# Transformer block with two feed-forward halves, dilated attention, convolution and gated mixing

A Trainium2 kernel in raw Bass, and a series of changes to it. Each change is traced through the code, then its result is given.

The kernel streams 220 weight slabs through two buffers: sync loads a slab, the pool splits it into `w_hi` and `w_lo`, and the tensor engine takes three products per tile into the eight banks of `ps`. The scalar engine does activations, rounding copies and many of the stores and reloads, while the vector engine scales, merges and adds. In the part shown in detail, sixteen side-gate products (`hu`) overlap the row statistics, the merge of the attention slots, and the pool's centring and summing of squares of the convolution output. After it come three sets of sixteen products, counted by `ya_ready`, `yc_ready` and `wo_ready`, which pass through the banks in the order of `projection_banks` or plainly. Counting semaphores alone order the engines: each writer of a bank or buffer waits for the count that its last reader gives, or for one that comes after it.

## The inputs

The reference program's inputs, by name, type and shape:

~~~text
x: float32 [1, 1024, 1024]
ffn1_norm: float32 [1, 1024]
ffn1_w_gate: float32 [1, 1024, 2816]
ffn1_w_up: float32 [1, 1024, 2816]
ffn1_w_down: float32 [1, 2816, 1024]
mix_norm: float32 [1, 1024]
w_in: float32 [1, 1024, 8704]
conv_dw_kernel: float32 [1, 31, 1024]
conv_dw_bias: float32 [1, 1024]
conv_ln_gain: float32 [1, 1024]
conv_ln_bias: float32 [1, 1024]
conv_w_out: float32 [1, 1024, 1024]
attn_w_out: float32 [1, 512, 1024]
w_o: float32 [1, 1024, 1024]
ffn2_norm: float32 [1, 1024]
ffn2_w_gate: float32 [1, 1024, 2816]
ffn2_w_up: float32 [1, 1024, 2816]
ffn2_w_down: float32 [1, 2816, 1024]
final_norm: float32 [1024]
~~~

## The kernel

This version passes the check below. Parts that the changes do not touch are left out, as marked.

~~~python
from contextlib import ExitStack
import numpy as np
import concourse.bass as bass
from concourse import mybir
F32 = mybir.dt.float32
F32R = mybir.dt.float32r
ALU = mybir.AluOpType
ACT = mybir.ActivationFunctionType
AXX = mybir.AxisListType.X
P = 128
SEQ = 1024
D_MODEL = 1024
KT = D_MODEL // P
HALF = 512
D_FF = 2816
CHUNKS = D_FF // (2 * P)
TAPS = 31
PAD = TAPS - 1
ZROW = PAD + SEQ
SLOTS = 4
GROUPS = 3
DILATION = (1, 4, 16)
SCALE = float(P) ** -0.5
EPS = 1e-6
MASKED = 1e30
NBLK = SEQ // P
PAIRS = NBLK // 2
FFN_SLABS = 6 * CHUNKS
A_SLABS = 2 * KT
B_UNITS = 22
SLAB_A = FFN_SLABS
SLAB_B = SLAB_A + A_SLABS
SLAB_C = SLAB_B + 2 * B_UNITS
SLAB_D = SLAB_C + KT
SLAB_E = SLAB_D + 4
SLAB_F = SLAB_E + KT
SLAB_G = SLAB_F + KT
N_SLABS = SLAB_G + FFN_SLABS
V_NORM1, V_MIX, V_NORM2, V_FINAL, V_LNG, V_LNB, V_DWB = range(0, 56, 8)
V_TAPS = 56
N_VEC = V_TAPS + KT * TAPS
C_IDENT, C_MEAN = 0, P
N_CONST = 2 * P
N_SLOPES = SLOTS * GROUPS
N_DIST = 512 + 256
def build_block(nc, w_slabs, x_in, vecs, consts, slopes_in, dists, out):
    x_kept = nc.dram_tensor("x_kept", (KT, P, SEQ), F32, kind="Internal").ap()
    o_kept = nc.dram_tensor("o_kept", (SLOTS, GROUPS, P, SEQ), F32, kind="Internal").ap()
    factors_kept = nc.dram_tensor("factors_kept", (SLOTS, GROUPS, SEQ), F32, kind="Internal").ap()
    gates_kept = nc.dram_tensor("gates_kept", (2 * KT, P, SEQ), F32, kind="Internal").ap()
    with ExitStack() as ctx:
        def alloc(name, shape, dt=F32, scope=ctx):
            return scope.enter_context(nc.sbuf_tensor(name, shape, dt))
        def sem(name):
            return ctx.enter_context(nc.semaphore(name))
# ... lines 56 to 91 left out
                a_hi = alloc("a_hi", [P, SLOTS, SEQ], F32R, scope=merging)
                a_lo = alloc("a_lo", [P, SLOTS, SEQ], F32R, scope=merging)
                m_rows = alloc("m_rows", [P, GROUPS, SEQ], scope=merging)
                d_rows = alloc("d_rows", [P, GROUPS, SEQ], scope=merging)
                y_mean = alloc("y_mean", [P, SEQ], scope=merging)
        x_t = alloc("x_t", [P, KT, SEQ])
        with ExitStack() as ffn:
            f_hi = alloc("f_hi", [P, 2, SEQ], F32R, scope=ffn)
            f_lo = alloc("f_lo", [P, 2, SEQ], F32R, scope=ffn)
        with ExitStack() as mixed:
            alloc("gap", [P, KT * (ZROW - SEQ) + 16], scope=mixed)
            mx_hi = alloc("mx_hi", [P, KT, SEQ], F32R, scope=mixed)
            mx_lo = alloc("mx_lo", [P, KT, SEQ], F32R, scope=mixed)
        dist_full = dist[:, 0:512]
        dist_diag = dist[:, 512:768].rearrange("p (a k) -> p a k", a=2)
        o_after = d_rows[:, :, :].rearrange("p g (r t) -> p r g t", r=2)
        factor_back = m_rows[:, :, :].rearrange("p g (r t) -> p r g t", r=2)
        y_square = zbuf[:, KT, 0:SEQ].rearrange("p (h t) -> p h t", h=2)
        ps = ctx.enter_context(nc.psum_tensor("ps", [P, 8, HALF], F32))
        def bank(b):
            return ps[:, b, :]
        projection_banks = (4, 5, 0, 1, 2, 3, 6, 7)
        def projection_bank(i):
            return bank(projection_banks[i % 8])
        slab_loaded = [sem(f"slab_loaded{i}") for i in range(2)]
        slab_rounded, slab_split, slab_used = sem("slab_rounded"), sem("slab_split"), sem("slab_used")
        one_made = sem("one_made")
        vec_loaded, const_loaded, slopes_loaded, dist_loaded = (
            sem("vec_loaded"), sem("const_loaded"), sem("slopes_loaded"), sem("dist_loaded"))
        x_loaded = [[sem(f"x_loaded{d}_{h}") for h in range(2)] for d in range(KT)]
        x_back = [sem(f"x_back{d}") for d in range(KT)]
        x_stored = sem("x_stored")
        gate_ready, gate_scaled, gate_act, gate_weighted = (
            sem("gate_ready"), sem("gate_scaled"), sem("gate_act"), sem("gate_weighted"))
        up_ready, gated, f_rounded, f_ready = (
            sem("up_ready"), sem("gated"), sem("f_rounded"), sem("f_ready"))
        down_ready, down_added = sem("down_ready"), sem("down_added")
        prep_scaled, prep_rounded, prep_ready = sem("prep_scaled"), sem("prep_rounded"), sem("prep_ready")
        squared, square_added = sem("squared"), sem("square_added")
        mean_ready, mean_shifted, root_ready, rstd_ready = (
            sem("mean_ready"), sem("mean_shifted"), sem("root_ready"), sem("rstd_ready"))
        conv_step, ysum_added = sem("conv_step"), sem("ysum_added")
        proj_ready, proj_used = sem("proj_ready"), sem("proj_used")
        side_act = sem("side_act")
        side_stored = [sem(f"side_stored{h}") for h in range(2)]
# ... lines 137 to 160 left out
        def tokens(h):
            return slice(h * HALF, (h + 1) * HALF)
        def down_tile(i):
            return 4 * (i // 8) + i % 4, i // 4 % 2
        def tile_major(i):
            return i // 2, i % 2
        def o_back(n):
            return o_ahead[n][:, 0:GROUPS] if n < 2 else o_after[:, n % 2]
        def half_major(i):
            return i % KT, i // KT
        def split_natural(ap, dil, h):
            return ap.rearrange("p (i r) -> p r i", r=dil) if dil > 1 else ap
        def split_permuted(ap, dil, h):
            if dil == 1:
                return ap[:, tokens(h)]
            n = HALF // dil
            return ap.rearrange("p (r i) -> p r i", r=dil)[:, :, h * n:(h + 1) * n]
        def pair_in_natural(ap, dil, j):
            if dil == 1:
                return ap[:, 2 * P * j:2 * P * (j + 1)]
            n = 2 * P * dil // SEQ
            v = ap.rearrange("p (i r) -> p r i", r=dil)
            return v[:, n * j:n * (j + 1), :]
        def pair_psum(ap, dil):
            n = 2 * P * dil // SEQ
            return ap.rearrange("p (r i) -> p r i", r=n) if dil > 1 else ap
        def has_prev(g, b):
            return (b > 0, b % 2 == 1, False)[g]
        def pair_span(g, j, x):
            if g == 2:
                return x.rearrange("p (a k) -> p a k", a=2)[:, :, P:2 * P]
            return x if has_prev(g, 2 * j) else x[:, P:512]
        block = ctx.enter_context(nc.Block())
        @block.sync
        def _(sp):
# ... lines 196 to 200 left out
            with sp.Fori(1, N_SLABS // 2) as it:
                for i in range(2):
                    sp.wait_ge(slab_split, it * 2 + (i - 1))
                    sp.dma_start(raw[:, i], w_slabs[it * 2 + i]).then_inc(slab_loaded[i], 16)
            for i in range(16):
                d, h = half_major(i)
# ... lines 207 to 210 left out
        def _(pool):
            nc.gpsimd.memset(one[:, :], 1.0).then_inc(one_made, 1)
            pool.wait_ge(one_made, 1)
            def split(it, i):
                pool.wait_ge(slab_loaded[i], it * 16 + 16)
                nc.gpsimd.tensor_tensor(w_hi[i][:, :], raw[:, i], one[:, :].to_broadcast([P, 1024]), ALU.mult).then_inc(slab_rounded, 1)
                pool.wait_ge(slab_rounded, it * 2 + (i + 1))
                nc.gpsimd.tensor_tensor(w_lo[i][:, :], raw[:, i], w_hi[i][:, :].bitcast(F32),
                                        ALU.subtract).then_inc(slab_split, 1)
            for i in range(2):
                split(0, i)
            def split_next(it, i):
                pool.wait_ge(slab_used, it * 2 + i)
                split(it, i)
            def centre(i):
                d, h = tile_major(i)
                pool.wait_ge(mean_saved, h + 1)
                nc.gpsimd.tensor_tensor(zbuf[:, d, tokens(h)], zbuf[:, d, tokens(h)], y_mean[:, tokens(h)],
                                        ALU.subtract).then_inc(centred, 1)
            def add_ysquare(i):
                d, h = tile_major(i)
                pool.wait_ge(ysquared, i + 1)
                if d == 0:
                    nc.gpsimd.tensor_copy(acc[:, tokens(h)], y_square[:, h]).then_inc(ysquare_added, 1)
                else:
                    pool.wait_ge(ysquare_added, i - 1)
                    nc.gpsimd.tensor_tensor(acc[:, tokens(h)], acc[:, tokens(h)], y_square[:, h],
                                            ALU.add).then_inc(ysquare_added, 1)
            with pool.Fori(1, SLAB_C // 2) as it:
                for i in range(2):
                    split_next(it, i)
            sums_before = (0, 0, 2, 5, 7, 8, 10, 12, 14, 17, 17)
            for n in range(10):
                split_next(SLAB_C // 2 + n // 2, n % 2)
                for i in range(sums_before[n], sums_before[n + 1]):
                    if i < 16:
                        centre(i)
                    if 1 <= i <= 16:
                        add_ysquare(i - 1)
            with pool.Fori(SLAB_D // 2 + 1, N_SLABS // 2) as it:
                for i in range(2):
                    split_next(it, i)
        @block.tensor
        def _(pe):
            def products(dst, slot, cols, moving, done, opens_slab=False, before=None):
                last = len(cols) - 1
                for k, (c, (m_hi, m_lo)) in enumerate(zip(cols, moving)):
                    if before is not None:
                        before(k)
                    first = pe.matmul(dst, w_hi[slot][:, c], m_hi, start=(k == 0), stop=False)
                    if opens_slab and k == 0:
                        first.then_inc(slab_used, 1)
                    pe.matmul(dst, w_hi[slot][:, c], m_lo, start=False, stop=False)
                    end = pe.matmul(dst, w_lo[slot][:, c], m_hi, start=False, stop=(k == last))
                end.then_inc(done, 1)
            def model_products(dst, slot, h, done, a=h_hi, b=h_lo, before=None):
                products(dst, slot, [slice(k * P, (k + 1) * P) for k in range(KT)],
                         [(a[:, k, tokens(h)], b[:, k, tokens(h)]) for k in range(KT)],
                         done, opens_slab=(h == 0), before=before)
            def tiles_made(made, n, where, h):
                count = {where(i): n + i + 1 for i in range(16)}
                return lambda k: pe.wait_ge(made, count[k, h])
            def statistics(n, src_ready, banks=(6, 7), done=mean_ready):
                pe.wait_ge(const_loaded, 16)
                pe.wait_ge(src_ready, n)
                for h in range(2):
                    pe.matmul(bank(banks[h]), mean_ones, acc[:, tokens(h)],
                              start=True, stop=True).then_inc(done, 1)
            def gated_chunk(c, slab, free, after_two=None, making=None):
                for f in range(2):
                    for w, done in enumerate((gate_ready, up_ready)):
                        for h in range(2):
                            if h == 0:
                                pe.wait_ge(slab_split, slab + (2 * f + w + 1))
                            free(4 * f + 2 * w + h)
                            model_products(bank(4 * f + 2 * w + h), w, h, done,
                                           before=making(h) if making and f + w == 0 else None)
                    if f == 0 and after_two is not None:
                        after_two()
# ... lines 290 to 305 left out
            def first_free(sem_before, count, b, n):
                if b >= 6:
                    pe.wait_ge(mean_shifted, 2 * n + b - 5)
                elif sem_before is not None:
                    pe.wait_ge(sem_before, count + b)
# ... lines 311 to 314 left out
            def first_statistics(sem_before, count, n):
                pe.wait_ge(sem_before, count)
                statistics(n, square_added)
# ... lines 318 to 324 left out
            def proj_half(b, u, h):
                hu = 2 * u + h
                if h == 0:
                    pe.wait_ge(slab_split, b * B_UNITS + (SLAB_B + u + 1))
                if hu > 3:
                    pe.wait_ge(proj_used, b * 44 + (hu - 3))
                else:
                    pe.wait_ge(gate_scaled if hu < 2 else gated, 4 * (CHUNKS + 3) + hu % 2 + 1)
                if hu == 3:
                    pe.wait_ge(proj_used, b * 43 + 1)
                model_products(bank(hu % 4), u % 2, h, proj_ready)
            def attend(b, m, p):
# ... lines 337 to 361 left out
                if p < PAIRS:
                    pe.wait_ge(proj_used, b * 44 + (6 * m + 4))
                    if 4 * m + p:
                        pe.wait_ge(s_made, a4 + p)
# ... lines 366 to 373 left out
                if p < 2:
                    pe.wait_ge(proj_used, b * 44 + (6 * m + 6))
                    if 2 * m + p:
                        pe.wait_ge(v_ready, a2 + p)
# ... lines 378 to 381 left out
            with pe.Fori(0, 2) as b:
                for hu in range(2 * B_UNITS):
# ... lines 384 to 387 left out
                    if 6 <= hu < 42:
                        attend(b, hu // 6 - 1, hu % 6)
                pe.wait_ge(proj_used, b * 44 + 43)
            def stat_rows(i):
                src = (m_stat, d_stat)[i // 3]
                if i == 1:
                    pe.wait_ge(mean_saved, 2)
                if i > 1:
                    pe.wait_ge(rows_ready, i - 1)
                for blk in range(NBLK):
                    last = pe.transpose(ps[0:SLOTS, 4 + i % 2 * 2 + blk // 4, (blk % 4) * P:(blk % 4 + 1) * P],
                                        src[:, :, i % 3, blk], ident)
                last.then_inc(rows_turned, 1)
            for hu in range(2 * KT):
                if hu % 2 == 0:
                    pe.wait_ge(slab_split, SLAB_C + hu // 2 + 1)
                if hu < 4:
                    pe.wait_ge(proj_used, 88 + hu - 3)
                elif hu < 6:
                    pe.wait_ge(rows_ready, 5)
                else:
                    pe.wait_ge(proj_used, 88 + hu - 5)
                model_products(bank(hu % 6), hu // 2 % 2, hu % 2, proj_ready)
                if hu == 0:
                    pe.wait_ge(o_saved, 48)
                    statistics(KT + 1, ysum_added, (6, 7), ymean_ready)
                    stat_rows(0)
                if hu == 1:
                    stat_rows(1)
                    stat_rows(2)
                if hu == 2:
                    stat_rows(3)
                    stat_rows(4)
                    stat_rows(5)
            pe.wait_ge(slab_split, SLAB_D + 1)
            for k in range(SLOTS):
                for i in range(4):
                    d, h = tile_major(i)
                    c = slice(k * 256 + d * P, k * 256 + (d + 1) * P)
                    if k == 0:
                        pe.wait_ge(proj_used, 99 + i)
                    if d == 0:
                        pe.wait_ge(a_ready, 2 * k + h + 1)
                    first = pe.matmul(projection_bank(i), w_hi[0][:, c], a_hi[:, k, tokens(h)], start=(k == 0), stop=False)
                    if k == 0 and i == 0:
                        first.then_inc(slab_used, 1)
                    pe.matmul(projection_bank(i), w_hi[0][:, c], a_lo[:, k, tokens(h)], start=False, stop=False)
                    end = pe.matmul(projection_bank(i), w_lo[0][:, c], a_hi[:, k, tokens(h)],
                                    start=False, stop=(k == SLOTS - 1))
                    if k == SLOTS - 1:
                        end.then_inc(ya_ready, 1)
                if k == 1:
                    pe.wait_ge(rows_ready, 6)
                    statistics(16, ysquare_added)
            for i in range(4, 16):
                d, h = tile_major(i)
                if i % 4 == 0:
                    pe.wait_ge(slab_split, SLAB_D + i // 4 + 1)
                if i < 6:
                    pe.wait_ge(proj_used, 99 + i)
                elif i < 8:
                    pe.wait_ge(mean_shifted, 6)
                else:
                    pe.wait_ge(ya_used, i - 7)
                products(projection_bank(i), i // 4 % 2,
                         [slice(k * 256 + (d % 2) * P, k * 256 + (d % 2 + 1) * P) for k in range(SLOTS)],
                         [(a_hi[:, k, tokens(h)], a_lo[:, k, tokens(h)]) for k in range(SLOTS)],
                         ya_ready, opens_slab=(i % 4 == 0))
            for i in range(16):
                if i % 2 == 0:
                    pe.wait_ge(slab_split, SLAB_E + i // 2 + 1)
                if i < 8:
                    pe.wait_ge(ya_used, i + 9)
                else:
                    pe.wait_ge(yc_gated, i - 7)
                model_products(projection_bank(i), i // 2 % 2, i % 2, yc_ready,
                               before=tiles_made(norm_ready, 0, tile_major, i) if i < 2 else None)
            for i in range(16):
                if i % 2 == 0:
                    pe.wait_ge(slab_split, SLAB_F + i // 2 + 1)
                if i < 8:
                    pe.wait_ge(yc_gated, 9 + projection_banks.index(i))
                else:
                    pe.wait_ge(wo_added, i - 7)
                model_products(bank(i % 8), i // 2 % 2, i % 2, wo_ready, mx_hi, mx_lo,
                               before=tiles_made(mx_ready, 0, tile_major, i) if i < 2 else None)
            ffn_chunk(CHUNKS + 4, CHUNKS, SLAB_G, lambda b: first_free(wo_added, 9, b, 3),
                      lambda: first_statistics(wo_added, 16, 48),
                      lambda h: tiles_made(prep_ready, 32, tile_major, h))
            with pe.Fori(CHUNKS + 1, 2 * CHUNKS) as c:
                ffn_chunk(c + 4, c, c * 6 + (SLAB_G - 6 * CHUNKS),
                          lambda b: pe.wait_ge(down_added, c * 16 + (b - 7)))
            pe.wait_ge(down_added, 32 * CHUNKS)
            pe.wait_ge(square_added, 64)
            for blk in range(NBLK):
                last = pe.matmul(ps[:, 6, blk:blk + 1], acc[:, blk * P:(blk + 1) * P], mean_ones[:, 0:1],
                                 start=True, stop=True)
            last.then_inc(mean_ready, 1)
            pe.wait_ge(rstd_ready, 9)
            for blk in range(NBLK):
                last = pe.matmul(ps[:, blk // 4, (blk % 4) * P:(blk % 4 + 1) * P],
                                 tok_rstd[:, blk:blk + 1].to_broadcast([P, P]), ident, start=True, stop=True)
                if blk % 4 == 3:
                    last.then_inc(rstd_spread, 1)
        @block.scalar
        def _(act):
            act.dma_start(vec[:, :], vecs).then_inc(vec_loaded, 16)
            for d in range(KT):
                act.dma_start(x_t[:, d, tokens(0)], x_in[d][:, tokens(0)]).then_inc(x_loaded[d][0], 16)
            def prep(n, where, squares=False):
                for i in range(16):
                    d, h = where(i)
                    act.wait_ge(prep_scaled, 16 * n + i + 1)
                    nc.scalar.activation(h_hi[:, d, tokens(h)], hid[:, i % 2], ACT.Copy).then_inc(prep_rounded, 1)
                    if n == 1 and h == 1:
                        act.dma_start(x_kept[d], x_t[:, d]).then_inc(x_stored, 16)
                    if squares:
                        square(n, i, where)
            def square(n, i, where):
                d, h = where(i)
                if i >= 2:
                    act.wait_ge(square_added, 16 * n + i - 1)
                nc.scalar.activation(gbuf[:, i % 2], x_t[:, d, tokens(h)], ACT.Square).then_inc(squared, 1)
            def squares(n, where):
                for i in range(16):
                    square(n, i, where)
            def root(n, dst=rstd):
                for h in range(2):
                    act.wait_ge(mean_shifted, 2 * n + h + 1)
                    nc.scalar.activation(dst[:, tokens(h)], dst[:, tokens(h)], ACT.Sqrt).then_inc(root_ready, 1)
            def gate(c, f, func):
                for h in range(2):
                    act.wait_ge(gate_scaled, c * 4 + (2 * f + h + 1))
                    nc.scalar.activation(gbuf[:, h], gbuf[:, h], func).then_inc(gate_act, 1)
            def ffn_chunk(c):
                for f in range(2):
                    gate(c, f, ACT.Silu)
                    for h in range(2):
                        act.wait_ge(gated, c * 4 + (2 * f + h + 1))
                        nc.scalar.activation(f_hi[:, f, tokens(h)], hid[:, h], ACT.Copy).then_inc(f_rounded, 1)
            prep(0, half_major)
            squares(0, half_major)
# ... lines 530 to 542 left out
            def side_gate(n, tile, h):
                nc.scalar.activation(gbuf[:, h], gbuf[:, h], ACT.Sigmoid).then_inc(side_act, 1)
                act.wait_ge(side_act, n)
                act.dma_start(gates_kept[tile][:, tokens(h)], gbuf[:, h]).then_inc(side_stored[h], 16)
            def attend(b, m, p):
                g = m % GROUPS
# ... lines 549 to 577 left out
            with act.Fori(0, 2) as b:
                for hu in range(6, 2 * B_UNITS):
                    if hu >= 36:
                        i = hu - 36
                        act.wait_ge(proj_used, b * 44 + (hu + 1))
                        side_gate(b * 8 + (i + 1), b * 4 + i // 2, i % 2)
                    if hu < 42:
                        attend(b, hu // 6 - 1, hu % 6)
                act.wait_ge(o_stored, b * 96 + 96)
            def side(i):
                act.wait_ge(proj_used, 89 + i)
                side_gate(17 + i, KT + i // 2, i % 2)
            def rows(i):
                dst, dil = (m_rows, d_rows)[i // 3][0:SLOTS, i % 3, :], DILATION[i % 3]
                act.wait_ge(rows_turned, i + 1)
                for h in range(2):
                    src = ps[0:SLOTS, 4 + i % 2 * 2 + h, :]
                    if dil == 1:
                        view = dst[:, tokens(h)]
                    else:
                        view = dst.rearrange("p (i r) -> p r i", r=dil)[:, h * dil // 2:(h + 1) * dil // 2, :]
                        src = src.rearrange("p (r i) -> p r i", r=dil // 2)
                    last = nc.scalar.activation(view, src, ACT.Copy)
                last.then_inc(rows_ready, 1)
            def ysquare(i):
                d, h = tile_major(i)
                act.wait_ge(centred, i + 1)
                if i >= 2:
                    act.wait_ge(ysquare_added, i - 1)
                nc.scalar.activation(y_square[:, h], zbuf[:, d, tokens(h)], ACT.Square).then_inc(ysquared, 1)
            def ysquares(first, end):
                for i in range(first, end):
                    ysquare(i)
            def merge(n):
                s, h = tile_major(n)
                act.wait_ge(merged, n + 1)
                nc.scalar.activation(a_hi[:, s, tokens(h)], o_back(n)[:, 0], ACT.Copy).then_inc(a_rounded, 1)
            def load_o(n):
                s, h = tile_major(n)
                act.dma_start(o_back(n), o_kept[s].rearrange("g e t -> e g t")[:, :, tokens(h)])\
                   .then_inc(o_back_loaded[n % 4], 16)
            def load_factors(n):
                s, h = tile_major(n)
                act.dma_start(factor_back[:, n % 2],
                              factors_kept[s:s + 1, :, tokens(h)].to_broadcast([P, GROUPS, HALF]))\
                   .then_inc(factor_loaded[n % 2], 16)
            side(0)
            for h in range(2):
                act.wait_ge(ymean_ready, h + 1)
                nc.scalar.activation(y_mean[:, tokens(h)], bank(6 + h), ACT.Copy).then_inc(mean_saved, 1)
            rows(0)
            side(1)
# ... lines 630 to 642 left out
            ysquares(3, 4)
            act.wait_ge(o_stored, 16 * SLOTS * GROUPS)
            load_o(0)
            load_o(1)
            side(4)
            ysquares(4, 6)
            act.wait_ge(weights_ready, 3)
            act.dma_start(factors_kept, m_rows[0:SLOTS, :, :]).then_inc(factors_stored, 16)
            side(5)
            act.wait_ge(factors_stored, 16)
# ... lines 653 to 673 left out
            def load_gate(n):
                if n >= 2:
                    act.wait_ge(ya_used if n < 18 else yc_gated, n - 1 if n < 18 else n - 17)
                tile, h = tile_major(n)
                act.dma_start(gbuf[:, n % 2], gates_kept[(tile + KT) % (2 * KT)][:, tokens(h)])\
                   .then_inc(gate_back[n % 2], 16)
# ... lines 680 to 683 left out
            for i in range(16):
# ... lines 685 to 688 left out
                act.wait_ge(norm_act, i + 1)
                nc.scalar.activation(h_hi[:, d, tokens(h)], hid[:, i % 2], ACT.Copy).then_inc(norm_rounded, 1)
                if i >= 1:
                    load_gate(i + 1)
            load_gate(17)
            for i in range(16):
                d, h = tile_major(i)
                act.wait_ge(mixed_made, i + 1)
                nc.scalar.activation(mx_hi[:, d, tokens(h)], hid[:, i % 2], ACT.Copy).then_inc(mx_rounded, 1)
                if i + 2 < 16:
                    load_gate(18 + i)
# ... lines 700 to 713 left out
        def _(dve):
            v = nc.vector
            def prep_scale(n, i, gain, where):
                d, h = where(i)
                if i >= 2:
                    dve.wait_ge(prep_ready, 16 * n + i - 1)
                v.tensor_scalar(hid[:, i % 2], x_t[:, d, tokens(h)], vec[:, gain + d:gain + d + 1], None,
                                ALU.mult).then_inc(prep_scaled, 1)
            def prep_rest(n, i, where):
                d, h = where(i)
                dve.wait_ge(prep_rounded, 16 * n + i + 1)
                v.tensor_tensor(h_lo[:, d, tokens(h)], hid[:, i % 2], h_hi[:, d, tokens(h)].bitcast(F32),
                                ALU.subtract).then_inc(prep_ready, 1)
            def add_square(n, i, where):
                d, h = where(i)
                dve.wait_ge(squared, 16 * n + i + 1)
                if d == 0:
                    v.tensor_copy(acc[:, tokens(h)], gbuf[:, i % 2]).then_inc(square_added, 1)
                else:
                    before = max(k for k in range(i) if where(k)[1] == h)
                    dve.wait_ge(square_added, 16 * n + before + 1)
                    v.tensor_tensor(acc[:, tokens(h)], acc[:, tokens(h)], gbuf[:, i % 2],
                                    ALU.add).then_inc(square_added, 1)
            def inverse_root(n, m, dst=rstd):
                for h in range(2):
                    dve.wait_ge(mean_ready, 2 * n + h + 1)
                    v.tensor_scalar(dst[:, tokens(h)], bank(6 + h), EPS, None, ALU.add).then_inc(mean_shifted, 1)
                for h in range(2):
                    dve.wait_ge(root_ready, m + h + 1)
                    v.reciprocal(dst[:, tokens(h)], dst[:, tokens(h)]).then_inc(rstd_ready, 1)
                dve.wait_ge(rstd_ready, 2 * n + 2)
            def gate(c, f, first=False):
                for h in range(2):
                    dve.wait_ge(gate_ready, c * 4 + (2 * f + h + 1))
                    if f == 1 or not first:
                        dve.wait_ge(gated, c * 4 + (2 * f + h - 1))
                    v.tensor_tensor(gbuf[:, h], bank(4 * f + h), rstd[:, tokens(h)], ALU.mult)\
                     .then_inc(gate_scaled, 1)
                    dve.wait_ge(gate_act, c * 4 + (2 * f + h + 1))
                    v.tensor_tensor(gbuf[:, h], gbuf[:, h], rstd[:, tokens(h)], ALU.mult)\
                     .then_inc(gate_weighted, 1)
            def up(c, f, h, dst):
                dve.wait_ge(up_ready, c * 4 + (2 * f + h + 1))
                dve.wait_ge(gate_weighted, c * 4 + (2 * f + h + 1))
                v.tensor_tensor(dst, bank(4 * f + 2 + h), gbuf[:, h], ALU.mult).then_inc(gated, 1)
            def ffn_gates(c, cf, first=False):
                for f in range(2):
                    gate(c, f, first)
                    for h in range(2):
                        if f == 1:
                            dve.wait_ge(f_ready, cf * 4 + (h + 1))
                        up(c, f, h, hid[:, h])
                        dve.wait_ge(f_rounded, cf * 4 + (2 * f + h + 1))
                        v.tensor_tensor(f_lo[:, f, tokens(h)], hid[:, h], f_hi[:, f, tokens(h)].bitcast(F32),
                                        ALU.subtract).then_inc(f_ready, 1)
            def add_down(cd, i):
                d, h = down_tile(i)
                dve.wait_ge(down_ready, cd * 16 + (i + 1))
                v.scalar_tensor_tensor(x_t[:, d, tokens(h)], bank(i % 8), 0.5, x_t[:, d, tokens(h)],
                                       ALU.mult, ALU.add).then_inc(down_added, 1)
            dve.wait_ge(vec_loaded, 16)
            for i in range(17):
# ... lines 776 to 802 left out
            dve.wait_ge(x_stored, 16 * KT)
            v.memset(zbuf[:, :, 0:PAD], 0.0).then_inc(conv_step, 1)
            v.memset(acc[:, :], 0.0).then_inc(ysum_added, 1)
            def conv_taps(tile, first, end):
                y = zbuf[:, tile, 0:SEQ]
                for t in range(first, end):
# ... lines 809 to 814 left out
                    else:
                        dve.wait_ge(conv_step, tile * TAPS + (t + 1))
                        v.scalar_tensor_tensor(y, z, k, y, ALU.mult, ALU.add).then_inc(conv_step, 1)
                if end == TAPS:
                    dve.wait_ge(conv_step, tile * TAPS + (TAPS + 1))
# ... lines 820 to 833 left out
            def take_proj(b, u, h):
                m, kind = u // 3, u % 3
                dil = DILATION[m % GROUPS]
                dst = (q_t[:, m % 2, :], k_t[:, m % 2, :], v_t[:, :])[kind]
                dve.wait_ge(proj_ready, b * 44 + (2 * u + h + 1))
                v.tensor_tensor(split_permuted(dst, dil, h), split_natural(bank((2 * u + h) % 4), dil, h),
                                split_natural(rstd[:, tokens(h)], dil, h), ALU.mult).then_inc(proj_used, 1)
            def take_gate(b, u, h, n, src):
                dve.wait_ge(proj_ready, b * 44 + (2 * u + h + 1))
                if n is not None:
                    dve.wait_ge(side_stored[h], n)
                v.tensor_tensor(gbuf[:, h], src, rstd[:, tokens(h)], ALU.mult).then_inc(proj_used, 1)
            def soften(b, m, p):
                g = m % GROUPS
# ... lines 848 to 851 left out
                v.scalar_tensor_tensor(pair_span(g, p, dst), d, slopes[:, bass.ds(slot * GROUPS + g, 1)],
                                       pair_span(g, p, ps[:, 4, :]), ALU.mult, ALU.add).then_inc(s_made, 1)
                dve.wait_ge(s_made, a4 + (p + 1))
                peaks = m_stat[:, slot, g, 2 * p:2 * p + 2]
# ... lines 856 to 861 left out
                dve.wait_ge(max_made, a4 * 2 + (2 * p + 2))
                v.tensor_scalar(neg_max[:, p % 2, :], peaks, -SCALE, None, ALU.mult).then_inc(max_negated, 1)
            dve.wait_ge(slopes_loaded, 16)
            dve.wait_ge(dist_loaded, 16)
# ... lines 866 to 881 left out
            def side(i):
                take_gate(2, i // 2, i % 2, 128 + 16 * (i // 2), bank(i % 6))
# ... lines 884 to 887 left out
            d_g = [d_rows[0:SLOTS, g, :] for g in range(GROUPS)]
            dve.wait_ge(rows_ready, 3)
            v.tensor_tensor(top, m_g[0], m_g[1], ALU.max).then_inc(row_step, 1)
            dve.wait_ge(row_step, 1)
# ... lines 892 to 895 left out
            side(2)
            dve.wait_ge(rows_ready, 6)
            for g in range(GROUPS):
                dve.wait_ge(exp_ready, g + 1)
                v.tensor_tensor(d_g[g], d_g[g], m_g[g], ALU.mult).then_inc(row_step, 1)
            side(3)
            side(4)
# ... lines 903 to 909 left out
            for g in range(GROUPS):
                v.tensor_tensor(m_g[g], m_g[g], d_g[0], ALU.mult).then_inc(weights_ready, 1)
            for i in range(5, 8):
                side(i)
            def merge(n):
# ... lines 915 to 918 left out
                for g in range(GROUPS):
                    v.tensor_tensor(o[g], o[g], factor_back[:, n % 2, g], ALU.mult).then_inc(factor_used, 1)
                dve.wait_ge(factor_used, GROUPS * n + 2)
                v.tensor_tensor(o[0], o[0], o[1], ALU.add).then_inc(merge_step, 1)
# ... lines 923 to 928 left out
            for n in range(8):
                merge(n)
                side(8 + n)
                if n == 6:
                    for h in range(2):
                        dve.wait_ge(mean_ready, 4 + h + 1)
                        v.tensor_scalar(acc[:, tokens(h)], bank(6 + h), EPS, None, ALU.add).then_inc(mean_shifted, 1)
            for h in range(2):
                dve.wait_ge(root_ready, 4 + h + 1)
                v.reciprocal(acc[:, tokens(h)], acc[:, tokens(h)]).then_inc(rstd_ready, 1)
            dve.wait_ge(rstd_ready, 6)
            for i in range(17):
                if i < 16:
                    d, h = tile_major(i)
                    if i >= 2:
                        dve.wait_ge(norm_ready, i - 1)
                    v.scalar_tensor_tensor(hid[:, i % 2], zbuf[:, d, tokens(h)], vec[:, V_LNG + d:V_LNG + d + 1],
                                           acc[:, tokens(h)], ALU.mult, ALU.mult).then_inc(norm_made, 1)
                if i >= 1:
                    d, h = tile_major(i - 1)
                    dve.wait_ge(norm_rounded, i)
                    v.tensor_tensor(h_lo[:, d, tokens(h)], hid[:, (i - 1) % 2], h_hi[:, d, tokens(h)].bitcast(F32),
                                    ALU.subtract).then_inc(norm_ready, 1)
                    dve.wait_ge(ya_ready, i)
                    dve.wait_ge(gate_back[(i - 1) % 2], 16 * ((i - 1) // 2 + 1))
                    v.tensor_tensor(zbuf[:, d, tokens(h)], projection_bank(i - 1), gbuf[:, (i - 1) % 2],
                                    ALU.mult).then_inc(ya_used, 1)
            for i in range(17):
                if i < 16:
                    d, h = tile_major(i)
                    dve.wait_ge(yc_ready, i + 1)
                    dve.wait_ge(gate_back[i % 2], 16 * (8 + i // 2 + 1))
                    dve.wait_ge(mx_ready if i >= 2 else norm_ready, i - 1 if i >= 2 else 16)
                    v.tensor_tensor(hid[:, i % 2], projection_bank(i), gbuf[:, i % 2], ALU.mult).then_inc(yc_gated, 1)
                    dve.wait_ge(yc_gated, i + 1)
                    dve.wait_ge(ya_used, i + 1)
                    v.tensor_tensor(hid[:, i % 2], hid[:, i % 2], zbuf[:, d, tokens(h)], ALU.add)\
                     .then_inc(mixed_made, 1)
                if i >= 1:
                    d, h = tile_major(i - 1)
                    dve.wait_ge(mx_rounded, i)
                    v.tensor_tensor(mx_lo[:, d, tokens(h)], hid[:, (i - 1) % 2], mx_hi[:, d, tokens(h)].bitcast(F32),
                                    ALU.subtract).then_inc(mx_ready, 1)
            for i in range(17):
                if i < 16:
                    d, h = tile_major(i)
                    dve.wait_ge(wo_ready, i + 1)
                    dve.wait_ge(x_back[d], 16)
                    v.tensor_tensor(x_t[:, d, tokens(h)], bank(i % 8), x_t[:, d, tokens(h)], ALU.add)\
                     .then_inc(wo_added, 1)
                    dve.wait_ge(wo_added, i + 1)
                    prep_scale(2, i, V_NORM2, tile_major)
                if i >= 1:
                    prep_rest(2, i - 1, tile_major)
                    add_square(2, i - 1, tile_major)
# ... lines 984 to 1001 left out
            for i in range(16):
                d, h = half_major(i)
                dve.wait_ge(rstd_spread, h + 1)
                v.scalar_tensor_tensor(x_t[:, d, tokens(h)], x_t[:, d, tokens(h)], vec[:, V_FINAL + d:V_FINAL + d + 1],
                                       bank(h), ALU.mult, ALU.mult).then_inc(final_made, 1)
def _shape_constants():
    consts = np.zeros((P, N_CONST), np.float32)
# ... lines 1009 to 1023 left out
    return consts, slope_cols, dists
def _columns(w, first):
    return w[:, first:first + P].reshape(KT, P, P).transpose(1, 0, 2).reshape(P, 1024)
def _ffn_slabs(gate, up, down):
    for c in range(CHUNKS):
        for f in range(2):
            yield _columns(gate, (2 * c + f) * P)
            yield _columns(up, (2 * c + f) * P)
        rows = down[2 * c * P:2 * (c + 1) * P].reshape(2, P, 2, HALF)
        for j in range(2):
            yield rows[:, :, j].transpose(1, 0, 2).reshape(P, 1024)
# ... lines 1035 to 1060 left out
def kernel(**inputs):
# ... lines 1062 to 1078 left out
    args = [nc.dram_tensor(n, a.shape, F32, kind="ExternalInput").ap() for n, a in arrays.items()]
    out = nc.dram_tensor("out_t", (KT, P, SEQ), F32, kind="ExternalOutput").ap()
# ... lines 1081 to 1084 left out
~~~

## The check

Each version is built for the chip and then run in the instruction-level simulator with its race detector on. The run must end, and the outputs must be finite and agree with the reference within bounds. A version can fail by a data race (a PSUM bank conflict among them), a semaphore race, a deadlock, NaN or inf, wrong values, a read of memory that it has not written, or a refusal by the build. The simulator fills memory that was never written with NaN and refuses most reads of bytes that still belong to an earlier tile.

## Change 1, to the kernel above

This one passes the check and is taken as given; a later change starts from it.

~~~diff
--- before.py
+++ after.py
@@ -110,9 +110,6 @@
         ps = ctx.enter_context(nc.psum_tensor("ps", [P, 8, HALF], F32))
         def bank(b):
             return ps[:, b, :]
-        projection_banks = (4, 5, 0, 1, 2, 3, 6, 7)
-        def projection_bank(i):
-            return bank(projection_banks[i % 8])
         slab_loaded = [sem(f"slab_loaded{i}") for i in range(2)]
         slab_rounded, slab_split, slab_used = sem("slab_rounded"), sem("slab_split"), sem("slab_used")
         one_made = sem("one_made")
@@ -239,15 +236,15 @@
             with pool.Fori(1, SLAB_C // 2) as it:
                 for i in range(2):
                     split_next(it, i)
-            sums_before = (0, 0, 2, 5, 7, 8, 10, 12, 14, 17, 17)
-            for n in range(10):
+            sums_before = (0, 0, 2, 4, 6, 8, 11, 14, 17)
+            for n in range(8):
                 split_next(SLAB_C // 2 + n // 2, n % 2)
                 for i in range(sums_before[n], sums_before[n + 1]):
                     if i < 16:
                         centre(i)
                     if 1 <= i <= 16:
                         add_ysquare(i - 1)
-            with pool.Fori(SLAB_D // 2 + 1, N_SLABS // 2) as it:
+            with pool.Fori(SLAB_C // 2 + 4, N_SLABS // 2) as it:
                 for i in range(2):
                     split_next(it, i)
         @block.tensor
@@ -419,37 +416,37 @@
                     stat_rows(3)
                     stat_rows(4)
                     stat_rows(5)
+                if hu == 15:
+                    pe.wait_ge(rows_ready, 6)
+                    statistics(16, ysquare_added)
             pe.wait_ge(slab_split, SLAB_D + 1)
             for k in range(SLOTS):
                 for i in range(4):
                     d, h = tile_major(i)
                     c = slice(k * 256 + d * P, k * 256 + (d + 1) * P)
                     if k == 0:
-                        pe.wait_ge(proj_used, 99 + i)
+                        pe.wait_ge(proj_used, 101 + i)
                     if d == 0:
                         pe.wait_ge(a_ready, 2 * k + h + 1)
-                    first = pe.matmul(projection_bank(i), w_hi[0][:, c], a_hi[:, k, tokens(h)], start=(k == 0), stop=False)
+                    first = pe.matmul(bank(i), w_hi[0][:, c], a_hi[:, k, tokens(h)], start=(k == 0), stop=False)
                     if k == 0 and i == 0:
                         first.then_inc(slab_used, 1)
-                    pe.matmul(projection_bank(i), w_hi[0][:, c], a_lo[:, k, tokens(h)], start=False, stop=False)
-                    end = pe.matmul(projection_bank(i), w_lo[0][:, c], a_hi[:, k, tokens(h)],
-                                    start=False, stop=(k == SLOTS - 1))
+                    pe.matmul(bank(i), w_hi[0][:, c], a_lo[:, k, tokens(h)], start=False, stop=False)
+                    end = pe.matmul(bank(i), w_lo[0][:, c], a_hi[:, k, tokens(h)], start=False,
+                                    stop=(k == SLOTS - 1))
                     if k == SLOTS - 1:
                         end.then_inc(ya_ready, 1)
-                if k == 1:
-                    pe.wait_ge(rows_ready, 6)
-                    statistics(16, ysquare_added)
             for i in range(4, 16):
                 d, h = tile_major(i)
                 if i % 4 == 0:
                     pe.wait_ge(slab_split, SLAB_D + i // 4 + 1)
                 if i < 6:
-                    pe.wait_ge(proj_used, 99 + i)
+                    pe.wait_ge(proj_used, 95 + i)
                 elif i < 8:
                     pe.wait_ge(mean_shifted, 6)
                 else:
                     pe.wait_ge(ya_used, i - 7)
-                products(projection_bank(i), i // 4 % 2,
+                products(bank(i % 8), i // 4 % 2,
                          [slice(k * 256 + (d % 2) * P, k * 256 + (d % 2 + 1) * P) for k in range(SLOTS)],
                          [(a_hi[:, k, tokens(h)], a_lo[:, k, tokens(h)]) for k in range(SLOTS)],
                          ya_ready, opens_slab=(i % 4 == 0))
@@ -460,13 +457,13 @@
                     pe.wait_ge(ya_used, i + 9)
                 else:
                     pe.wait_ge(yc_gated, i - 7)
-                model_products(projection_bank(i), i // 2 % 2, i % 2, yc_ready,
+                model_products(bank(i % 8), i // 2 % 2, i % 2, yc_ready,
                                before=tiles_made(norm_ready, 0, tile_major, i) if i < 2 else None)
             for i in range(16):
                 if i % 2 == 0:
                     pe.wait_ge(slab_split, SLAB_F + i // 2 + 1)
                 if i < 8:
-                    pe.wait_ge(yc_gated, 9 + projection_banks.index(i))
+                    pe.wait_ge(yc_gated, i + 9)
                 else:
                     pe.wait_ge(wo_added, i - 7)
                 model_products(bank(i % 8), i // 2 % 2, i % 2, wo_ready, mx_hi, mx_lo,
@@ -951,7 +948,7 @@
                                     ALU.subtract).then_inc(norm_ready, 1)
                     dve.wait_ge(ya_ready, i)
                     dve.wait_ge(gate_back[(i - 1) % 2], 16 * ((i - 1) // 2 + 1))
-                    v.tensor_tensor(zbuf[:, d, tokens(h)], projection_bank(i - 1), gbuf[:, (i - 1) % 2],
+                    v.tensor_tensor(zbuf[:, d, tokens(h)], bank((i - 1) % 8), gbuf[:, (i - 1) % 2],
                                     ALU.mult).then_inc(ya_used, 1)
             for i in range(17):
                 if i < 16:
@@ -959,7 +956,7 @@
                     dve.wait_ge(yc_ready, i + 1)
                     dve.wait_ge(gate_back[i % 2], 16 * (8 + i // 2 + 1))
                     dve.wait_ge(mx_ready if i >= 2 else norm_ready, i - 1 if i >= 2 else 16)
-                    v.tensor_tensor(hid[:, i % 2], projection_bank(i), gbuf[:, i % 2], ALU.mult).then_inc(yc_gated, 1)
+                    v.tensor_tensor(hid[:, i % 2], bank(i % 8), gbuf[:, i % 2], ALU.mult).then_inc(yc_gated, 1)
                     dve.wait_ge(yc_gated, i + 1)
                     dve.wait_ge(ya_used, i + 1)
                     v.tensor_tensor(hid[:, i % 2], hid[:, i % 2], zbuf[:, d, tokens(h)], ALU.add)\
~~~

## Change 2, to the kernel above

~~~diff
--- before.py
+++ after.py
@@ -239,15 +239,15 @@
             with pool.Fori(1, SLAB_C // 2) as it:
                 for i in range(2):
                     split_next(it, i)
-            sums_before = (0, 0, 2, 5, 7, 8, 10, 12, 14, 17, 17)
-            for n in range(10):
+            sums_before = (0, 0, 2, 5, 7, 8, 10, 12, 17)
+            for n in range(8):
                 split_next(SLAB_C // 2 + n // 2, n % 2)
                 for i in range(sums_before[n], sums_before[n + 1]):
                     if i < 16:
                         centre(i)
                     if 1 <= i <= 16:
                         add_ysquare(i - 1)
-            with pool.Fori(SLAB_D // 2 + 1, N_SLABS // 2) as it:
+            with pool.Fori(SLAB_C // 2 + 4, N_SLABS // 2) as it:
                 for i in range(2):
                     split_next(it, i)
         @block.tensor
~~~

The change shortens the pool's unrolled run from ten slab splits to eight, does the last five `sums_before` steps after the eighth, and starts the closing loop one iteration earlier. Two things are to be checked: whether the unrolled run and the `Fori` together split each slab exactly once in order, and whether those last sums can finish without anything that needs the split of slab `SLAB_D`.

`split_next(it, i)` splits slab `it * 2 + i` and first waits for `slab_used` at that number. The loop before the run ends with slab 125. With SLAB_C at 126, n from 0 to 7 gives slabs 126 to 133, and `pool.Fori(SLAB_C // 2 + 4, N_SLABS // 2)` begins at 67, slab 134, and ends with slab 219. Every slab is split once and in order, so `slab_split` keeps its meaning.

Steps 12 to 16 now follow slab 133, and the last awaits `ysquared` at 16. Products `hu` 14 and 15 use slab 133, so all sixteen run without slab 134. In the kernel above the tensor engine holds at `k == 1` of the `SLOTS` loop until `ysquare_added` is 16, while `ya_ready` first rises at `k == SLOTS - 1`. The squares therefore did not rest on `ya_ready`. Ahead of that hold, slab 134's products signal only `slab_used`, which the pool awaits for slab 135.

The sums finish, and the split of slab 134 needs `slab_used` at 134, from `hu` 14, and its load, for which sync awaits `slab_split` at 133.

Verdict: it passes the check.

Result: the version passed the check.

## Change 3, on top of change 2

~~~diff
--- before.py
+++ after.py
@@ -466,7 +466,7 @@
                 if i % 2 == 0:
                     pe.wait_ge(slab_split, SLAB_F + i // 2 + 1)
                 if i < 8:
-                    pe.wait_ge(yc_gated, 9 + projection_banks.index(i))
+                    pe.wait_ge(yc_gated, i + 9)
                 else:
                     pe.wait_ge(wo_added, i - 7)
                 model_products(bank(i % 8), i // 2 % 2, i % 2, wo_ready, mx_hi, mx_lo,
~~~

The change replaces the count in the `yc_gated` wait before the first eight `wo_ready` products, `9 + projection_banks.index(i)`, with `i + 9`. Two things are to be checked: whether for each `i` below 8 the new count covers the vector engine's last read of `bank(i)` through `projection_bank`, and whether the `mx_ready` waits in `tiles_made` order the products that the count alone does not.

The `yc_ready` products lie in `projection_bank`, so the second eight tiles put tiles 10, 11, 12, 13 in banks 0 to 3, tiles 8 and 9 in banks 4 and 5, and 14 and 15 in banks 6 and 7. Their reads raise `yc_gated` to 11, 12, 13, 14 for banks 0 to 3. The new counts there are 9, 10, 11, 12, each short by two. For banks 4 to 7 the counts 13 to 16 suffice.

Product 0 also awaits `mx_ready` at 2k + 1. At k = 7 that is 15, which the vector engine gives only after its wait for `yc_gated` at 16. Products 1 to 3 stand behind it on the tensor queue, so they are ordered.

Product 0 itself is not. Its first matmul, with `start=True`, needs `yc_gated` at 9 and `mx_ready` at 1. The multiply of tile 10 comes later, after `mx_ready` 9, and reads bank 0. Nothing orders that read and the overwrite. The Trainium skill's PSUM page calls such a meeting in one bank a collision: a data race on `ps`.

Verdict: it fails with a data race.

Result: the version failed with a data race.

~~~text
PsumBankConflict: PSUM bank conflict (core 0): PE WRITE(ps) and the earlier DVE READ(ps) both use PSUM bank 0, partitions 0-31, and nothing orders them: the earlier instruction is DVE instruction #1174 and engine PE is only synchronized with DVE instructions through #1168. Two engines may not access one 2048-byte PSUM bank within the same 32-partition quadrant at the same time, reads included and whether or not their bytes overlap (here partitions 0-127 on DVE and 0-127 on PE): the bank is one single-ported RAM per partition and the hardware does not arbitrate. On trn2 the NEFF runs to completion and NRT reports TRAINIUM_NC_ERROR_TYPE_PSUM_COLLISION (NRT_EXEC_COMPLETED_WITH_ERR, code 1004), a colliding read can return corrupted data and a colliding Activation or DVE write is mostly dropped; measured for every pairing of a PE write, an Activation read or write and a DVE read or write in one block, clean across quadrants and across banks. Order the two with a semaphore wait, or put them on different banks. (neuron-cc's scheduler fences such pairs, in a pass concourse does not run; Tile serializes the accesses to each PSUM bank.)
[cut]
~~~

## Change 4, on top of change 1

~~~diff
--- before.py
+++ after.py
@@ -236,7 +236,7 @@
             with pool.Fori(1, SLAB_C // 2) as it:
                 for i in range(2):
                     split_next(it, i)
-            sums_before = (0, 0, 2, 4, 6, 8, 11, 14, 17)
+            sums_before = (0, 0, 2, 5, 7, 8, 10, 13, 17)
             for n in range(8):
                 split_next(SLAB_C // 2 + n // 2, n % 2)
                 for i in range(sums_before[n], sums_before[n + 1]):
~~~

The change redistributes the pool's `centre` and `add_ysquare` steps over the same eight slab splits by giving `sums_before` new inner entries. Two things are to be checked: whether each `ysquared` count awaited between two splits can be reached with only the slabs split so far, and whether `ysquare_added` reaches 16 without a slab that the tensor engine uses only after `statistics(16, ysquare_added)`.

Step i runs `centre(i)` and then `add_ysquare(i - 1)`, which awaits `ysquared` at i. The counts awaited before splits 128 to 133 are now 1, 4, 6, 7, 9 and 12. The first five equal those of the kernel above, whose entries also begin 0, 0, 2, 5, 7, 8, 10. The sixth is 12, where the version it starts from asks for 13.

Steps 10 and 13 move behind splits 132 and 133. Those splits await the first matmuls of `hu` 10 and 12, which need `proj_used` at 93 and 95, the vector engine's `side(4)` and `side(6)`. The latter awaits `side_stored[0]` at 176, filled by the scalar engine's `side(4)`, ahead of `ysquares(4, 6)`. No moved square is needed for either split, and the kernel above also has steps 10 and 13 behind these splits.

Steps 13 to 16 follow split 133, and split 134 comes after them in the `Fori`. `statistics(16, ysquare_added)` stands under `if hu == 15:`, behind a product of slab 133 and ahead of the wait for `slab_split` at 135. The sixteenth sum therefore needs no slab from `SLAB_D` on.

Verdict: it passes the check.

Result: the version passed the check.
